# A change to a kernel

A Trainium2 kernel in raw Bass. Each change is traced through the code before it is run; then its result is given, and at the end why.

## The inputs

From the reference program:

~~~python
D_MODEL = 1024
BATCH = 1
SEQ = 512
DEPTH = 2
CHUNK = 64
Q_BLOCK = 128
EPS = 1e-6
D_PLE = 256
D_FF = 2816
A_HEADS = 8
A_KV_HEADS = 2
A_HEAD_DIM = 64
A_WINDOW = 128
A_WINDOW_CHUNKS = A_WINDOW // CHUNK
S5_CH = 256
S5_GROUP = 16
S5_GROUPS = S5_CH // S5_GROUP
S5_STATE = 64
C_HEADS = 8
C_HEAD_DIM = 64
C_Q_RANK = 256
C_KV_RANK = 128
IDX_HEADS = 4
IDX_DIM = 64
TOPK_MAX = 256
D_HEADS = 4
D_HEAD_DIM = 64
EV_WIDTHS = (A_HEADS * A_HEAD_DIM, A_KV_HEADS * A_HEAD_DIM, A_KV_HEADS * A_HEAD_DIM, S5_CH)
EV_IN = A_HEADS * A_HEAD_DIM + 2 * A_KV_HEADS * A_HEAD_DIM + S5_CH
EV_OUT = A_HEADS * A_HEAD_DIM + S5_CH
OD_WIDTHS = (C_Q_RANK, C_KV_RANK, IDX_DIM, IDX_HEADS,
             2 * D_HEADS * D_HEAD_DIM, 2 * D_HEADS * D_HEAD_DIM, 2 * D_HEADS * D_HEAD_DIM)
OD_IN = C_Q_RANK + C_KV_RANK + IDX_DIM + IDX_HEADS + 6 * D_HEADS * D_HEAD_DIM
OD_OUT = C_HEADS * C_HEAD_DIM + 2 * D_HEADS * D_HEAD_DIM
kernel_name = 'hybrid_streaming_encoder'
~~~

The reference program's inputs, by name, type and shape:

~~~text
x: float32 [1, 512, 1024]
p: float32 [2, 1, 512, 256]
norms: float32 [2, 4, 1024]
ffn_w_gate: float32 [2, 2, 1024, 2816]
ffn_w_up: float32 [2, 2, 1024, 2816]
ffn_w_down: float32 [2, 2, 2816, 1024]
ple_w_gate: float32 [2, 1024, 1024]
ple_w_proj: float32 [2, 256, 1024]
ev_w_in: float32 [1, 1024, 1024]
ev_w_out: float32 [1, 768, 1024]
a_sinks: float32 [1, 8]
s5_lam_re: float32 [1, 16, 64]
s5_lam_im: float32 [1, 16, 64]
s5_log_dt: float32 [1, 16]
s5_b_re: float32 [1, 16, 64, 16]
s5_b_im: float32 [1, 16, 64, 16]
s5_c_re: float32 [1, 16, 16, 64]
s5_c_im: float32 [1, 16, 16, 64]
s5_d: float32 [1, 16, 16]
s5_w_glu: float32 [1, 256, 256]
od_w_in: float32 [1, 1024, 1988]
od_w_out: float32 [1, 1024, 1024]
c_q_norm: float32 [1, 256]
c_kv_norm: float32 [1, 128]
c_w_uq: float32 [1, 256, 512]
c_w_uk: float32 [1, 128, 8, 64]
c_w_uv: float32 [1, 128, 8, 64]
c_w_qidx: float32 [1, 256, 256]
d_lam_q1: float32 [1, 64]
d_lam_k1: float32 [1, 64]
d_lam_q2: float32 [1, 64]
d_lam_k2: float32 [1, 64]
d_head_norm: float32 [1, 128]
final_norm: float32 [1024]
~~~

## The kernel

This version passes the check below. Parts that the changes do not touch are left out, as marked.

~~~python
from contextlib import ExitStack
import math
import concourse.bass as bass
from concourse import mybir
F32 = mybir.dt.float32
F32R = mybir.dt.float32r
I32 = mybir.dt.int32
ACT = mybir.ActivationFunctionType
ALU = mybir.AluOpType
AX_X = mybir.AxisListType.X
MULT, ADD, SUB = ALU.mult, ALU.add, ALU.subtract
P = 128
D = 1024
T = 512
FF = 2816
KD = D // P
NF = FF // P
# ... lines 18 to 21 left out
GROUP = 4
# ... lines 23 to 35 left out
S5_J = S5_G // 2
S5_L = 8
# ... lines 38 to 46 stand in the diff
PLE_ORDER = ("P0", "G0", "G1", "G2", "G3", "G4", "P1", "G5", "G6", "G7")
LENGTHS = (FFN_UP + FFN_DOWN, EV_IN, EV_OUT, FFN_UP + FFN_DOWN, len(PLE_ORDER),
           FFN_UP + FFN_DOWN, OD_IN, OD_OUT, FFN_UP + FFN_DOWN, len(PLE_ORDER))
STARTS = tuple(sum(LENGTHS[:i]) for i in range(len(LENGTHS) + 1))
# ... lines 51 to 72 left out
STEPS = ROUNDS + 2
# ... lines 74 to 94 left out
def encoder(nc, A, out):
    with ExitStack() as ctx:
# ... lines 97 to 99 left out
        def sem(name):
            return ctx.enter_context(nc.semaphore(name))
# ... lines 102 to 111 left out
        square, at_square = sb("square", [P, 2, T])
        std, at_std = sb("std", [P, T])
        sumsq, at_sumsq = sb("sumsq", [P, T])
        rstd, _ = sb("rstd", [P, T])
        ident, _ = sb("ident", [P, P])
        ones, _ = sb("ones", [P, P])
# ... lines 118 to 223 left out
        first_sq = over("first_sq", [P, KD, T], free_lo)
# ... lines 225 to 230 left out
        chunk_used = sem("chunk_used")
# ... lines 232 to 235 left out
        const_ready = sem("const_ready")
        h_ready = sem("h_ready")
        x_hi_ready = sem("x_hi_ready")
        x_lo_ready = sem("x_lo_ready")
# ... lines 240 to 246 stand in the diff
        p_loaded = sem("p_loaded")
        p_hi_ready = sem("p_hi_ready")
# ... lines 249 to 255 left out
        end = {n: sem(f"end_{n}") for n in ("square", "sums", "std", "rstd", "diag", "spread",
# ... lines 257 to 259 left out
        fast = {n: sem(f"fast_{n}") for n in (
            "x_gained", "x_normed", "x_sums", "x_hi", "x_ready", "w_sums", "t_hi",
            "t_ready", "product", "copied")}
# ... lines 263 to 291 left out
        def turn_of(first, j, i=0):
            return i + (first + j) // SLOTS
        def split_hi(act, first, j, i=0):
            if isinstance(i, int) and first + 4 * i + j >= CHUNKS:
                return
            slot = slot_of(first, j)
            act.wait_ge(raw_loaded[slot], turn_of(first, j, i) * 16 + 16)
            if not isinstance(i, int) or first + 4 * i + j >= SLOTS:
                act.wait_ge(chunk_used, i * 4 + (first + j - SLOTS + 1))
            act.activation(w_hi[:, slot], raw[:, slot], ACT.Copy).then_inc(hi_ready, 1)
        def split_lo(dve, first, j, i=0):
            if isinstance(i, int) and first + 4 * i + j >= CHUNKS:
                return
            slot = slot_of(first, j)
            dve.wait_ge(hi_ready, i * 4 + (first + j + 1))
# ... lines 307 to 313 stand in the diff
            t4 = t2 + 1 + b % 2
            return {"own": slice(turn, turn + 2), "B11": turn, "B21": turn + 1,
                    "T13": slice((turn + 2), (turn + 4)), "T1": turn + 2, "T3": turn + 3,
                    "T24": slice(t2, t4 + 1, t4 - t2), "T2": t2, "T4": t4,
# ... lines 318 to 320 left out
        def quarter(a, o):
            rows = slice(0, KH) if o == 4 else slice(KH, KD)
# ... lines 323 to 325 left out
        def tiles_before(n, k):
            return KD * (n - 1) + k + 1
# ... lines 328 to 334 stand in the diff
                dve.wait_ge(h_loaded[k // 2], 16)
            dve.scalar_tensor_tensor(out=x_lo[:, k], in0=h[:, k], scalar=gains[:, n, k:k + 1],
                                     in1=x_hi[:, k].bitcast(F32), op0=MULT, op1=SUB)\
               .then_inc(x_lo_ready, 1)
        def reciprocal_root(dve, n):
            dve.wait_ge(std_ready, n + 1)
            dve.reciprocal(rstd[:], std[:]).then_inc(rstd_ready, 1)
            dve.wait_ge(rstd_ready, n + 1)
        def act_low(dve, f, t):
            dve.wait_ge(ffn_sems["act_hi_ready"], t + 1 + NF * f)
            span = slice(t * T, (t + 1) * T)
            dve.tensor_tensor(act_lo[:, span], act_f[:, span], act_hi[:, span].bitcast(F32), SUB)\
               .then_inc(ffn_sems["act_ready"], 1)
        def tiles_split(j):
# ... lines 349 to 354 stand in the diff
                   .then_inc(s["gate_scaled"], 1)
            def up(t):
                dve.wait_ge(chunk_used, first + 2 * t + 2)
                dve.tensor_tensor(t2[:, t % 2], ps[:, PLAIN_BANKS[t][1]], rstd[:], MULT)\
                   .then_inc(s["up_scaled"], 1)
            def plain_product(t):
                dve.wait_ge(s["up_scaled"], t + 1 + NF * f)
                dve.wait_ge(s["silu_done"], t + 1 + NF * f)
                dve.tensor_tensor(act_f[:, t * T:(t + 1) * T], t2[:, t % 2], t1[:, t % 2], MULT)\
                   .then_inc(s["prod_done"], 1)
            def normalised(pair):
                rows = slice(2 * pair, 2 * pair + 2)
                dve.wait_ge(fast["x_gained"], KD * f + 2 * pair + 2)
                dve.tensor_tensor(xn[:, rows], xn[:, rows],
                                  rstd[:].unsqueeze(1).to_broadcast([P, 2, T]), MULT)\
                   .then_inc(fast["x_normed"], 1)
            def weight_sums(i, b):
# ... lines 372 to 378 left out
                dve.wait_ge(fast["w_sums"], counted(3, f, i, b, 1))
                dve.tensor_tensor(w_sum[:, 2], w_sum[:, 0], own[:, 3], ADD)\
                   .then_inc(fast["w_sums"], 1)
                dve.wait_ge(fast["w_sums"], counted(3, f, i, b, 2))
                dve.tensor_tensor(w_sum[:, 3], w_sum[:, 2], own[:, 1], ADD)\
                   .then_inc(fast["w_sums"], 1)
# ... lines 385 to 392 stand in the diff
                slot = slot_of(first, 2 * b)
                at = halves_of(first, b)[("own", "B22")[which]]
                src = raw_half[:, 2 * slot:2 * slot + 2] if which == 0 else raw_half[:, 2 * slot + 3]
                dve.wait_ge(hi_ready, i * 4 + (first + 2 * b + which + 1))
                dve.tensor_tensor(wf_lo[:, at], src, wf_hi[:, at].bitcast(F32), SUB)\
                   .then_inc(split_ready, 1)
            def gate_left(i, b):
                dve.wait_ge(fast["product"], counted(5, f, i, b, 4))
                dve.wait_ge(fast["copied"], counted(4, f, i, b, 1))
                dve.tensor_tensor(t1[:, b % 2, 0:HALF], ps[:, banks_of(b)[1], 0:HALF],
                                  part_sum[:, 0, HALF:], ADD).then_inc(s["gate_scaled"], 1)
            def up_right(i, b):
                dve.wait_ge(fast["copied"], counted(4, f, i, b, 4))
                dve.tensor_tensor(t2[:, b % 2, HALF:], part_sum[:, 3, HALF:], part_sum[:, 1, HALF:],
                                  ADD)
            def up_left(i, b):
                dve.wait_ge(chunk_used, i * 4 + (first + 2 * b + 1))
                dve.tensor_tensor(t2[:, b % 2, 0:HALF], ps[:, banks_of(b)[2], 0:HALF],
                                  part_sum[:, 2, HALF:], ADD).then_inc(s["up_scaled"], 1)
            def product(i, b):
                dve.wait_ge(s["up_scaled"], i * 2 + (b + 1) + NF * f)
                dve.wait_ge(s["silu_done"], i * 2 + (b + 1) + NF * f)
                dve.scalar_tensor_tensor(out=act_f[:, bass.ds((i * 2 + b) * T, T)],
                                         in0=t2[:, b % 2], scalar=-1.0, in1=t1[:, b % 2],
                                         op0=MULT, op1=MULT).then_inc(s["prod_done"], 1)
            def residual_sums():
                done = 4 * f
# ... lines 420 to 426 left out
                dve.wait_ge(fast["x_sums"], done + 1)
# ... lines 428 to 430 left out
                dve.wait_ge(fast["x_sums"], done + 3)
# ... lines 432 to 434 left out
            def residual_lo(o):
                dve.wait_ge(fast["x_hi"], 7 * f + o + 1)
                if o < 4:
                    dst, src, hi = xs_lo[:, o], x_sum[:, o], xs_hi[:, o]
                elif o == 4:
                    dst, src, hi = corner_lo[:], quarter(xn, o), corner_hi[:]
# ... lines 441 to 522 stand in the diff
                if d < GROUP - 1:
                    dve.wait_ge(tile_done, 3 * (2 * q + group) + d + 1)
                else:
                    dve.wait_ge(chunk_used, first + steps * (group + 1))
# ... lines 527 to 555 left out
        def ple_dve(dve, layer, n, first, last=False):
# ... lines 557 to 571 left out
            for j, what in enumerate(PLE_ORDER):
                if what != "G1":
                    split_lo(dve, first, AHEAD + j)
                if what[0] == "G":
# ... lines 576 to 582 left out
                    dve.wait_ge(chunk_used, first + j + 1)
                    if k >= GROUP:
                        dve.wait_ge(chunk_used, first + PLE_ORDER.index("P1") + 1)
# ... lines 586 to 599 left out
        def scale_tile(dve, n, first, j, bank, dsts):
            dve.wait_ge(chunk_used, first + j + 1)
# ... lines 602 to 881 left out
        def od_dve(dve):
# ... lines 883 to 941 left out
            def select(count):
                for number in range(chosen[1], min(chosen[1] + count, STEPS * len(CHOOSING))):
                    chosen[1] += 1
                    b, at = divmod(number, STEPS)
# ... lines 946 to 969 left out
            def mask(u):
# ... lines 971 to 977 left out
                if u >= 3:
                    dve.wait_ge(od_s["turned"], u - 2)
# ... lines 980 to 1028 left out
            def add_part(t):
# ... lines 1030 to 1032 left out
                else:
                    dve.wait_ge(chunk_used, STARTS[7] + 2 * group + 2)
# ... lines 1035 to 1037 left out
            def update(k):
# ... lines 1039 to 1042 left out
                else:
                    dve.wait_ge(chunk_used, STARTS[7] + 4 + 2 * group + 2)
# ... lines 1045 to 1104 left out
            for k in range(KD):
# ... lines 1106 to 1110 left out
                if k == GROUP + 1:
                    split_lo(dve, first, OD_IN + 9)
            gained_lo(dve, 6, KD - 1)
        @block.vector
        def _(dve):
            dve.wait_ge(gains_loaded, 16)
            for k in range(KD):
                gained_lo(dve, 0, k)
# ... lines 1119 to 1124 stand in the diff
            ev_in_dve(dve, 1, STARTS[1])
            ev_dve(dve)
            down_dve(dve, 2, STARTS[2], EV_OUT // 2, 1, 1.0, split=2)
            ffn_up_dve(dve, 1, 2, STARTS[3])
            down_dve(dve, 3, STARTS[3] + FFN_UP, NF // 2, 2, 0.5, lambda v: embedding_lo(v, 0), f=1)
# ... lines 1130 to 1149 left out
        def _(sp):
# ... lines 1151 to 1209 left out
            sp.wait_ge(end["out"], POOL_OUT)
            sp.dma_start(rows[:, 0:POOL_OUT], result[:, 0:POOL_OUT]).then_inc(stored, 16)
# ... lines 1212 to 1225 stand in the diff
                pool.wait_ge(h_ready, tiles_before(n, k))
                if k == 0:
                    pool.wait_ge(ssq_ready, n)
# ... lines 1229 to 1238 stand in the diff
            for dst, name in ((b_re, "s5_b_re"), (b_im, "s5_b_im"), (c0_re, "s5_c_re"),
                              (c0_im, "s5_c_im")):
                pool.dma_start(dst[:], A[name]).then_inc(tab_in, 16)
        def placed_zero(pool):
            pool.wait_ge(chunk_used, STARTS[0] + FFN_UP + NF // 2 + 6)
            pool.memset(placed[:], 0.0).then_inc(tab_zero, 1)
        def ev_pool(pool):
# ... lines 1246 to 1249 left out
            for m in range(NQ):
                if m == 2:
                    pool.wait_ge(chunk_used, STARTS[2])
# ... lines 1253 to 1257 left out
        def load_embedding(pool, layer, segment):
            pool.wait_ge(chunk_used, STARTS[segment + 1] - NF // 2 + 3)
            pool.dma_start(p_raw[:], A["pT"][layer].rearrange("(k p) t -> p k t", p=P))\
                .then_inc(p_loaded, 16)
        def od_pool(pool):
            pool.wait_ge(chunk_used, STARTS[6])
# ... lines 1264 to 1299 left out
        def _(pool):
            pool.memset(eps[:], EPS).then_inc(const_ready, 1)
            pool.memset(ones[:], 1.0).then_inc(const_ready, 1)
            pool.memset(minus[:], -1.0).then_inc(const_ready, 1)
            pool.memset(ident[:], 0.0).then_inc(const_ready, 1)
            pool.wait_ge(const_ready, 4)
# ... lines 1306 to 1312 stand in the diff
            ev_pool(pool)
            sum_squares(pool, 2)
            load_embedding(pool, 0, 3)
            sum_squares(pool, 3)
            sum_squares(pool, 4)
            sum_squares(pool, 5)
# ... lines 1319 to 1323 left out
            for k in range(POOL_OUT):
                pool.tensor_scalar(result[:, k], h[:, k], gains[:, 8, k:k + 1], None, MULT)\
                    .then_inc(end["gained"], 1)
            pool.wait_ge(end["copied"], 1)
            pool.wait_ge(end["gained"], POOL_OUT)
# ... lines 1329 to 1331 left out
        def root(act, n):
            act.wait_ge(ssq_ready, n + 1)
            act.activation(std[:], ps[:, 3 if n in (3, 7) else 4], ACT.Sqrt, bias=eps[:, 0:1],
                           scale=1.0 / D).then_inc(std_ready, 1)
# ... lines 1336 to 1342 left out
        def act_high(act, f, t, first=None):
            span = slice(t * T, (t + 1) * T)
            act.wait_ge(ffn_sems["prod_done"], t + 1 + NF * f)
            if t >= 2:
# ... lines 1347 to 1354 stand in the diff
            def gained(ks):
                if n == 0:
                    act.wait_ge(sum_step, KD - 1)
                for k in ks:
                    act.activation(xn[:, k], h[:, k], ACT.Copy, scale=gains[:, n, k:k + 1])\
                       .then_inc(fast["x_gained"], 1)
            def own_hi(i, b, which):
                slot = slot_of(first, 2 * b)
# ... lines 1363 to 1370 stand in the diff
                    act.wait_ge(chunk_used, i * 4 + (first + 2 * b - 1))
                act.activation(wf_hi[:, at], src, ACT.Copy).then_inc(hi_ready, 1)
# ... lines 1373 to 1380 stand in the diff
                act.activation(wf_hi[:, at], src, ACT.Copy).then_inc(fast["t_hi"], 1)
            def copy_part(i, b, which):
                bank = banks_of(b)[(0, 2, 0, 0)[which]]
                act.wait_ge(fast["product"], counted(5, f, i, b, (1, 2, 3, 5)[which]))
                act.wait_ge(s["up_scaled" if which else "gate_scaled"], i * 2 + b + NF * f)
                act.activation(part_sum[:, which, HALF:], ps[:, bank, 0:HALF],
                               ACT.Copy).then_inc(fast["copied"], 1)
            def silu_left(i, b):
                act.wait_ge(s["gate_scaled"], i * 2 + (b + 1) + NF * f)
                act.activation(t1[:, b % 2, 0:HALF], t1[:, b % 2, 0:HALF], ACT.Silu)
            def silu_right(i, b):
                act.wait_ge(chunk_used, i * 4 + (first + 2 * b + 2))
                act.wait_ge(s["prod_done"], i * 2 + (b - 1) + NF * f)
                act.activation(t1[:, b % 2, HALF:], ps[:, banks_of(b)[0], 0:HALF], ACT.Silu)\
                   .then_inc(s["silu_done"], 1)
            def residual_hi(o):
                if o < 4:
                    act.wait_ge(fast["x_sums"], 4 * f + (1, 3, 3, 4)[o])
                    dst, src = xs_hi[:, o], x_sum[:, o]
                else:
                    if o == 4:
# ... lines 1402 to 1477 stand in the diff
                if f is not None:
                    for t in tiles_split(j):
                        act_high(act, f, t, first)
                if j in early:
                    early[j](act)
            for j in range(steps):
                split_hi(act, first, AHEAD + steps + j)
                if j < GROUP and n < NORMS - 1:
                    gained_hi(act, n, j)
                if after and j == at:
                    after(act)
            if then:
                then(act)
# ... lines 1491 to 1496 stand in the diff
        def ple_act(act, layer, n, first, last=False):
            for j, what in enumerate(PLE_ORDER):
                if what != "G1":
                    split_hi(act, first, AHEAD + j)
# ... lines 1501 to 1518 left out
            if n + 1 < NORMS - 1:
                act.wait_ge(chunk_used, first + len(PLE_ORDER))
# ... lines 1521 to 1552 left out
        def exps(act, i):
            act.wait_ge(ev["bias"], i + 1)
            if i >= 2:
                act.wait_ge(ev["turned"], 2 * (i - 1))
# ... lines 1557 to 1563 left out
        def turned(act, i):
            if i == 0:
                act.wait_ge(tab_moved, 16 * S5_L)
            for kv in range(2):
                act.wait_ge(ev["turned"], 2 * i + kv + 1)
# ... lines 1569 to 1574 left out
        def ev_act(act):
# ... lines 1576 to 1588 left out
            def gate(t):
                act.wait_ge(s5["glu_done"], t + 1)
                if t == 0:
                    act.wait_ge(y_moved, 32)
                act.activation(glu[:, t], ps[:, t], ACT.Sigmoid).then_inc(s5["gate_ready"], 1)
# ... lines 1594 to 1600 left out
        def od_act(act):
# ... lines 1602 to 1623 left out
            def turned(u):
# ... lines 1625 to 1627 left out
                if u < D_UNITS:
                    act.wait_ge(od_s["turned"], u + 1)
# ... lines 1630 to 1636 left out
                act.wait_ge(od_s["turned"], u + 1)
                pair = slice(2 * (u % 2), 2 * (u % 2) + 2)
# ... lines 1639 to 1719 left out
            split_hi(act, first, OD_IN + 4)
            split_hi(act, first, OD_IN + 5)
            c_high(NQ - 1)
            split_hi(act, first, OD_IN + 6)
# ... lines 1724 to 1729 stand in the diff
        @block.scalar
        def _(act):
# ... lines 1732 to 1735 left out
            act.wait_ge(const_ready, 1)
# ... lines 1737 to 1739 left out
            split_hi(act, 0, 0)
# ... lines 1741 to 1747 stand in the diff
            ffn_up_act(act, 0, 0, STARTS[0], split=False)
# ... lines 1749 to 1751 left out
            down_act(act, 1, STARTS[0] + FFN_UP, NF // 2, early={1: angles},
# ... lines 1753 to 1766 left out
            for half in range(2):
                cols = slice(half * T // 2, (half + 1) * T // 2)
                act.wait_ge(h_ready, tiles_before(8, KD - 1) + half)
                act.activation(std[:, cols], h[:, KD - 1, cols], ACT.Square)\
                   .then_inc(end["square"], 1)
# ... lines 1772 to 1776 left out
        def in_chunk(pe, first, j, bank, i=0, n=None, rhs=(x_hi, x_lo), between=None, freed=None,
# ... lines 1778 to 1783 left out
            if n:
                pe.wait_ge(h_ready, tiles_before(n, GROUP))
# ... lines 1786 to 1797 left out
            if rows[-1] == KD - 1:
                last.then_inc(chunk_used, 1)
        def down_chunk(pe, first, j, group, start, stop_, rhs_hi, rhs_lo, i=0, whole=True,
# ... lines 1801 to 1803 left out
            for d in range(GROUP):
                if d in inside:
                    inside[d](pe)
                for row in range(2):
                    b = row * GROUP + d
# ... lines 1809 to 1812 left out
                if stop_ and d < GROUP - 1 and whole:
                    last.then_inc(tile_done, 1)
            last.then_inc(chunk_used, 1)
        def squares(pe, n):
            pe.wait_ge(sum_step, sums_before(n + 1))
            pe.matmul(ps[:, 3 if n in (3, 7) else 4], ones[:], sumsq[:], start=True, stop=True)\
              .then_inc(ssq_ready, 1)
# ... lines 1820 to 1836 stand in the diff
                    cols = slice(k * P, (k + 1) * P)
                    for part, (w, x) in enumerate(((wf_hi, hi), (wf_hi, lo), (wf_lo, hi))):
                        last = pe.matmul(ps[:, bank, 0:HALF], w[:, at, cols], x[:, k],
                                         start=(start and k == 0 and part == 0),
                                         stop=(stop and k == KH - 1 and part == 2),
                                         skip_group_check=True)
                last.then_inc(done, 1)
            def fast_tile(i, b):
                first_bank, left_bank, right_bank = banks_of(b)
# ... lines 1846 to 1875 stand in the diff
            for group in range(2):
# ... lines 1877 to 1892 left out
                if steps > 8:
                    with pe.Fori(0, 2, 1) as i:
                        for j in range(4):
                            at = i * 4 + (1 + j)
# ... lines 1897 to 1906 left out
        def ffn_pe(pe, f, n, first, between={}):
            ffn_up_pe(pe, f, n, first)
            pe.wait_ge(std_ready, n + 1)
            def ready(pe, m):
                pe.wait_ge(ffn_sems["act_ready"], m * 2 + 2 + NF * f)
            down_pe(pe, first + FFN_UP, NF // 2, ready, between)
        def ple_pe(pe, layer, n, first):
            for j, what in enumerate(PLE_ORDER):
                k = int(what[1])
                if what[0] == "P":
                    if k == 0:
                        pe.wait_ge(p_ready, layer + 1)
                        pe.wait_ge(h_ready, tiles_before(n, GROUP - 1))
                    else:
                        pe.wait_ge(ple_term, KD * layer + GROUP)
# ... lines 1922 to 1930 left out
                    last.then_inc(chunk_used, 1)
# ... lines 1932 to 1934 left out
                if k >= GROUP:
                    pe.wait_ge(ple_scaled, KD * layer + k - GROUP + 1)
# ... lines 1937 to 1950 left out
        def s5_turn_pe(pe):
            pe.wait_ge(tab, TAB["inputs"])
            pe.wait_ge(h_ready, tiles_before(1, GROUP - 1))
# ... lines 1954 to 2014 left out
        def turn(pe, i):
# ... lines 2016 to 2022 left out
            for kv in range(2):
# ... lines 2024 to 2026 left out
                last.then_inc(ev["turned"], 1)
# ... lines 2028 to 2040 left out
        def y_part(pe, c, state, last):
            pe.wait_ge(s5["state_ready"], 2)
            for g in range(S5_G):
                j, rows = g // 2, slice(S5_N * (g % 2), S5_N * (g % 2) + S5_N)
                done = pe.matmul(ps[:, 6 + g % 2, j * S5_C:(j + 1) * S5_C],
# ... lines 2046 to 2048 left out
            if last:
                done.then_inc(s5["y_done"], 1)
# ... lines 2051 to 2070 left out
        def od_pe(pe):
# ... lines 2072 to 2087 left out
            def index(b):
# ... lines 2089 to 2138 left out
            def turn(u):
# ... lines 2140 to 2156 left out
                last.then_inc(od_s["turned"], 1)
# ... lines 2158 to 2224 left out
            def out_tile(place, row0, d, bank, done):
                for m in range(2):
# ... lines 2227 to 2234 left out
                    if d == GROUP - 1:
                        last.then_inc(chunk_used, 1)
                if d < GROUP - 1:
                    last.then_inc(done, 1)
# ... lines 2239 to 2288 left out
        def _(pe):
# ... lines 2290 to 2315 left out
            pe.wait_ge(sum_step, sums_before(9) - 2)
# ... lines 2317 to 2343 left out
def layout(np, x):
    g = {k: np.asarray(v) for k, v in x.items()}
    def ffn(i, j):
        gate, up = (_out_tiles(np, g[n][i, j]) for n in ("ffn_w_gate", "ffn_w_up"))
        both = np.stack([gate, up], 1).reshape(-1, P, BLOCKS, P)
        return [both, _row_pairs(np, g["ffn_w_down"][i, j])]
    def ple(i):
        gate = _out_tiles(np, g["ple_w_gate"][i])
# ... lines 2352 to 2404 left out
~~~

## The check

Each version is built for the chip and then run in the instruction-level simulator with its race detector on. The run must end, and the outputs must be finite and agree with the reference within bounds. A version can fail by a data race, a semaphore race, a deadlock, NaN or inf, wrong values, a read of memory that it has not written, or a refusal by the build. The simulator fills memory that was never written with NaN and refuses most reads of bytes that still belong to an earlier tile.

## Change 1, to the kernel above

~~~diff
--- before.py
+++ after.py
@@ -38,9 +38,10 @@
 S5_C = T // S5_L
 S5_T = 2
 FFN_UP, FFN_DOWN = 2 * NF, NF
-PLAIN = 6
+PLAINS = (6, 6, 6, 6)
 PLAIN_BANKS = ((0, 1), (2, 3), (5, 6), (0, 1), (2, 3), (0, 1))
-FAST = NF - PLAIN
+SQUARED = (2, 6)
+FAST_BEFORE = tuple(sum(NF - p for p in PLAINS[:f]) for f in range(4))
 HALF = T // 2
 KH = KD // 2
 EV_IN, EV_OUT, OD_IN, OD_OUT = 8, 6, 16, 8
@@ -240,7 +241,7 @@
         sum_step = sem("sum_step")
         ssq_ready = sem("ssq_ready")
         std_ready = sem("std_ready")
-        first_squared = sem("first_squared")
+        squared = sem("squared")
         rstd_ready = sem("rstd_ready")
         tile_done = sem("tile_done")
         z_ready = sem("z_ready")
@@ -307,7 +308,7 @@
             dve.tensor_tensor(w_lo[:, slot], raw[:, slot], w_hi[:, slot].bitcast(F32), SUB)\
                .then_inc(split_ready, 1)
         def counted(each, f, i, b, n):
-            return i * (2 * each) + (each * (b - PLAIN + FAST * f) + n)
+            return i * (2 * each) + (each * (b - PLAINS[f] + FAST_BEFORE[f]) + n)
         def halves_of(first, b):
             turn = 2 * (first % SLOTS)
             t2 = (turn + 4) % (2 * SLOTS)
@@ -328,7 +329,9 @@
         AFTER = 8
         POOL_OUT = 2
         def sums_before(n):
-            return 0 if n == 0 else KD - 1 + (2 * KD - 1) * (n - 1)
+            return sum(KD - 1 if m == 0 else 2 * KD - 1 - GROUP * (m in SQUARED) for m in range(n))
+        def squares_before(n):
+            return KD + GROUP * SQUARED.index(n)
         def gained_lo(dve, n, k):
             dve.wait_ge(x_hi_ready, KD * n + k + 1)
             if n == 0:
@@ -349,6 +352,8 @@
             return range(2 if j == 0 else 4 + 2 * j, min(6 + 2 * j, NF))
         def ffn_up_dve(dve, f, n, first):
             s = ffn_sems
+            plain = PLAINS[f]
+            pair = plain // 2
             def gate(t):
                 dve.wait_ge(chunk_used, first + 2 * t + 1)
                 dve.tensor_tensor(t1[:, t % 2], ps[:, PLAIN_BANKS[t][0]], rstd[:], MULT)\
@@ -385,8 +390,8 @@
             def sums_lo(i, b, which):
                 at = halves_of(first, b)[("T24", "T13")[which]]
                 src = w_sum[:, 2:4] if which == 0 else w_sum[:, 0:2]
-                opening = isinstance(i, int) and 2 * i + b == PLAIN
-                dve.wait_ge(fast["t_hi"], counted(2, f, i, b, 2 - which if opening else 1 + which))
+                turned = isinstance(i, int) and 2 * i + b < plain + 2
+                dve.wait_ge(fast["t_hi"], counted(2, f, i, b, 2 - which if turned else 1 + which))
                 dve.tensor_tensor(wf_lo[:, at], src, wf_hi[:, at].bitcast(F32), SUB)\
                    .then_inc(fast["t_ready"], 1)
             def own_lo(i, b, which):
@@ -441,82 +446,136 @@
                 else:
                     dst, src, hi = (quarter(a, o) for a in (x_lo, xn, x_hi))
                 dve.tensor_tensor(dst, src, hi.bitcast(F32), SUB).then_inc(fast["x_ready"], 1)
-            def fast_tile(i, b, more=True, down=False):
-                if more:
-                    weight_sums(i, b + 1)
-                    sums_lo(i, b + 1, 0)
+            def opening_tile():
+                weight_sums(pair, 1)
+                gate_left(pair, 0)
+                own_lo(pair, 1, 0)
+                sums_lo(pair, 1, 1)
+                up_right(pair, 0)
+                sums_lo(pair, 1, 0)
+                own_lo(pair, 1, 1)
+                up_left(pair, 0)
+                product(pair, 0)
+            def fast_tile(i, b):
+                weight_sums(i, b + 1)
+                sums_lo(i, b + 1, 0)
                 gate_left(i, b)
-                if more:
-                    own_lo(i, b + 1, 0)
-                if down:
-                    split_lo(dve, first, FFN_UP)
+                own_lo(i, b + 1, 0)
                 up_right(i, b)
-                if more:
-                    sums_lo(i, b + 1, 1)
-                    own_lo(i, b + 1, 1)
-                if down:
-                    split_lo(dve, first, FFN_UP + 1)
-                    for t in range(2):
-                        act_low(dve, f, t)
+                sums_lo(i, b + 1, 1)
+                own_lo(i, b + 1, 1)
                 up_left(i, b)
                 product(i, b)
-            split_lo(dve, first, 2)
-            split_lo(dve, first, 3)
-            if n != 4:
+            def last_tile(i, b):
+                act_low(dve, f, 0)
+                act_low(dve, f, 1)
+                gate_left(i, b)
+                split_lo(dve, first, FFN_UP)
+                up_right(i, b)
+                split_lo(dve, first, FFN_UP + 1)
+                up_left(i, b)
+                product(i, b)
+            def passage_of_six():
+                split_lo(dve, first, 2)
+                split_lo(dve, first, 3)
+                if n != 4:
+                    split_lo(dve, first, 4)
+                if n == 0:
+                    split_lo(dve, first, 5)
+                reciprocal_root(dve, n)
+                gate(0)
+                up(0)
+                normalised(0)
+                normalised(1)
+                if n == 4:
+                    split_lo(dve, first, 4)
+                if n:
+                    split_lo(dve, first, 5)
+                plain_product(0)
+                normalised(2)
+                normalised(3)
+                gate(1)
+                up(1)
+                split_lo(dve, first, 6)
+                plain_product(1)
+                split_lo(dve, first, 7)
+                residual_sums()
+                gate(2)
+                up(2)
+                residual_lo(0)
+                residual_lo(1)
+                plain_product(2)
+                split_lo(dve, first, 8)
+                residual_lo(2)
+                residual_lo(3)
+                split_lo(dve, first, 9)
+                residual_lo(4)
+                gate(3)
+                up(3)
+                split_lo(dve, first, 10)
+                plain_product(3)
+                weight_sums(3, 0)
+                split_lo(dve, first, 11)
+                own_lo(3, 0, 0)
+                gate(4)
+                up(4)
+                sums_lo(3, 0, 1)
+                plain_product(4)
+                gate(5)
+                sums_lo(3, 0, 0)
+                up(5)
+                residual_lo(5)
+                plain_product(5)
+                own_lo(3, 0, 1)
+                residual_lo(6)
+            def passage_of_four():
+                split_lo(dve, first, 2)
+                split_lo(dve, first, 3)
+                reciprocal_root(dve, n)
+                gate(0)
+                up(0)
+                normalised(0)
+                normalised(1)
+                plain_product(0)
+                normalised(2)
+                normalised(3)
                 split_lo(dve, first, 4)
-            if n == 0:
+                residual_sums()
                 split_lo(dve, first, 5)
-            reciprocal_root(dve, n)
-            gate(0)
-            up(0)
-            normalised(0)
-            normalised(1)
-            if n == 4:
-                split_lo(dve, first, 4)
-            if n:
-                split_lo(dve, first, 5)
-            plain_product(0)
-            normalised(2)
-            normalised(3)
-            gate(1)
-            up(1)
-            split_lo(dve, first, 6)
-            plain_product(1)
-            split_lo(dve, first, 7)
-            residual_sums()
-            gate(2)
-            up(2)
-            residual_lo(0)
-            residual_lo(1)
-            plain_product(2)
-            split_lo(dve, first, 8)
-            residual_lo(2)
-            residual_lo(3)
-            split_lo(dve, first, 9)
-            residual_lo(4)
-            gate(3)
-            up(3)
-            split_lo(dve, first, 10)
-            plain_product(3)
-            weight_sums(3, 0)
-            split_lo(dve, first, 11)
-            own_lo(3, 0, 0)
-            gate(4)
-            up(4)
-            sums_lo(3, 0, 1)
-            plain_product(4)
-            gate(5)
-            sums_lo(3, 0, 0)
-            up(5)
-            residual_lo(5)
-            plain_product(5)
-            own_lo(3, 0, 1)
-            residual_lo(6)
-            with dve.Fori(PLAIN // 2, NF // 2 - 1, 1) as i:
+                gate(1)
+                up(1)
+                residual_lo(0)
+                residual_lo(1)
+                plain_product(1)
+                split_lo(dve, first, 6)
+                weight_sums(2, 0)
+                residual_lo(2)
+                residual_lo(3)
+                split_lo(dve, first, 7)
+                residual_lo(4)
+                own_lo(2, 0, 0)
+                gate(2)
+                up(2)
+                sums_lo(2, 0, 1)
+                plain_product(2)
+                gate(3)
+                sums_lo(2, 0, 0)
+                up(3)
+                residual_lo(5)
+                plain_product(3)
+                own_lo(2, 0, 1)
+                residual_lo(6)
+            if plain == 6:
+                passage_of_six()
+            else:
+                passage_of_four()
+            opening_tile()
+            fast_tile(pair, 1)
+            with dve.Fori(pair + 1, NF // 2 - 1, 1) as i:
                 fast_tile(i, 0)
                 fast_tile(i, 1)
             fast_tile(NF // 2 - 1, 0)
-            fast_tile(NF // 2 - 1, 1, more=False, down=True)
+            last_tile(NF // 2 - 1, 1)
         def down_dve(dve, n, first, steps, q, scale, after=None, early={}, beside=(), split=0, f=None):
             def update(k):
                 group, d = divmod(k, GROUP)
@@ -1119,6 +1178,12 @@
                 if k == 0:
                     split_lo(dve, 0, 0)
             split_lo(dve, 0, 1)
+            for k in range(1, KD):
+                dve.wait_ge(squared, k + 1)
+                if k > 1:
+                    dve.wait_ge(sum_step, k - 1)
+                dve.tensor_tensor(sumsq[:], first_sq[:, 0] if k == 1 else sumsq[:],
+                                  first_sq[:, k], ADD).then_inc(sum_step, 1)
             ffn_up_dve(dve, 0, 0, STARTS[0])
             down_dve(dve, 1, STARTS[0] + FFN_UP, NF // 2, 0, 0.5,
                      early=S5_EARLY, beside=S5_BESIDE, f=0)
@@ -1212,14 +1277,6 @@
             sp.wait_ge(stored, 16 * KD // 2)
         def sum_squares(pool, n, between=None):
             done = sums_before(n)
-            if n == 0:
-                for k in range(1, KD):
-                    pool.wait_ge(first_squared, k + 1)
-                    if k > 1:
-                        pool.wait_ge(sum_step, k - 1)
-                    pool.tensor_tensor(sumsq[:], first_sq[:, 0] if k == 1 else sumsq[:],
-                                       first_sq[:, k], ADD).then_inc(sum_step, 1)
-                return
             for k in range(KD - 1 if n == NORMS - 1 else KD):
                 if between and k == GROUP:
                     between(pool)
@@ -1229,10 +1286,15 @@
                     pool.tensor_tensor(sumsq[:], h[:, 0], h[:, 0], MULT).then_inc(sum_step, 1)
                     done += 1
                     continue
-                pool.tensor_tensor(square[:, k % 2], h[:, k], h[:, k], MULT).then_inc(sum_step, 1)
-                pool.wait_ge(sum_step, done + 1)
+                if n in SQUARED and k >= GROUP:
+                    pool.wait_ge(squared, squares_before(n) + k - GROUP + 1)
+                else:
+                    pool.tensor_tensor(square[:, k % 2], h[:, k], h[:, k], MULT)\
+                        .then_inc(sum_step, 1)
+                    done += 1
+                    pool.wait_ge(sum_step, done)
                 pool.tensor_tensor(sumsq[:], sumsq[:], square[:, k % 2], ADD).then_inc(sum_step, 1)
-                done += 2
+                done += 1
                 pool.wait_ge(sum_step, done)
         def s5_loads(pool):
             pool.wait_ge(chunk_used, STARTS[0] + FFN_UP)
@@ -1306,7 +1368,6 @@
             pool.affine_select(out=ident[:], in_=ident[:], compare_op=ALU.not_equal, fill=1.0,
                                base=0, pattern=[[-1, P]], channel_multiplier=1)\
                 .then_inc(const_ready, 1)
-            sum_squares(pool, 0)
             s5_loads(pool)
             sum_squares(pool, 1, placed_zero)
             pool.wait_ge(chunk_used, STARTS[1])
@@ -1347,8 +1408,13 @@
                 act.wait_ge(chunk_used, first - 1)
             act.activation(act_hi[:, span], act_f[:, span], ACT.Copy)\
                .then_inc(ffn_sems["act_hi_ready"], 1)
+        def tile_squared(act, n, k):
+            act.wait_ge(sum_step, sums_before(n) + min(2 * k - 3, k + 2))
+            act.activation(square[:, k % 2], h[:, k], ACT.Square).then_inc(squared, 1)
         def ffn_up_act(act, f, n, first, split=True):
             s = ffn_sems
+            plain = PLAINS[f]
+            pair = plain // 2
             def silu(tile):
                 act.wait_ge(s["gate_scaled"], tile + 1 + NF * f)
                 act.activation(t1[:, tile % 2], t1[:, tile % 2], ACT.Silu).then_inc(s["silu_done"], 1)
@@ -1363,8 +1429,8 @@
                 at = halves_of(first, b)[("own", "B22")[which]]
                 src = raw_half[:, 2 * slot:2 * slot + 2] if which == 0 else raw_half[:, 2 * slot + 3]
                 act.wait_ge(raw_loaded[slot + which], turn_of(first, 2 * b + which, i) * 16 + 16)
-                if isinstance(i, int) and 2 * i + b == PLAIN:
-                    act.wait_ge(chunk_used, first + 2 * PLAIN - (3, 0)[which])
+                if isinstance(i, int) and 2 * i + b == plain:
+                    act.wait_ge(chunk_used, first + 2 * plain - (3, 0)[which])
                 elif which == 0:
                     act.wait_ge(fast["product"], counted(5, f, i, b - 1, 4))
                 else:
@@ -1373,8 +1439,8 @@
             def sums_hi(i, b, which):
                 at = halves_of(first, b)[("T24", "T13")[which]]
                 src = w_sum[:, 2:4] if which == 0 else w_sum[:, 0:2]
-                if isinstance(i, int) and 2 * i + b == PLAIN:
-                    act.wait_ge(chunk_used, first + 2 * PLAIN - (1, 2)[which])
+                if isinstance(i, int) and 2 * i + b == plain:
+                    act.wait_ge(chunk_used, first + 2 * plain - (1, 2)[which])
                 else:
                     act.wait_ge(fast["product"], counted(5, f, i, b - 1, (3, 5)[which]))
                 act.wait_ge(fast["w_sums"], counted(3, f, i, b, (3, 1)[which]))
@@ -1402,76 +1468,121 @@
                         act.wait_ge(fast["x_normed"], 4 * f + 4)
                         dst = corner_hi[:]
                     else:
-                        act.wait_ge(chunk_used, first + 2 * PLAIN)
+                        act.wait_ge(chunk_used, first + 2 * plain)
                         dst = quarter(x_hi, o)
                     src = quarter(xn, o)
                 act.activation(dst, src, ACT.Copy).then_inc(fast["x_hi"], 1)
-            def fast_tile(i, b, more=True, down=False):
+            def opening_tile():
+                copy_part(pair, 0, 0)
+                copy_part(pair, 0, 1)
+                copy_part(pair, 0, 2)
+                own_hi(pair, 1, 0)
+                copy_part(pair, 0, 3)
+                sums_hi(pair, 1, 1)
+                silu_left(pair, 0)
+                sums_hi(pair, 1, 0)
+                own_hi(pair, 1, 1)
+                silu_right(pair, 0)
+            def fast_tile(i, b):
                 copy_part(i, b, 0)
                 copy_part(i, b, 1)
                 copy_part(i, b, 2)
-                if more:
-                    sums_hi(i, b + 1, 0)
-                    own_hi(i, b + 1, 0)
-                if down:
-                    act.wait_ge(fast["product"], counted(5, f, i, b, 4))
-                    split_hi(act, first, FFN_UP)
+                sums_hi(i, b + 1, 0)
+                own_hi(i, b + 1, 0)
                 copy_part(i, b, 3)
-                if more:
-                    sums_hi(i, b + 1, 1)
-                if down:
-                    split_hi(act, first, FFN_UP + 1)
-                    for t in range(2):
-                        act_high(act, f, t)
+                sums_hi(i, b + 1, 1)
                 silu_left(i, b)
-                if more:
-                    own_hi(i, b + 1, 1)
+                own_hi(i, b + 1, 1)
                 silu_right(i, b)
-            if split:
+            def last_tile(i, b):
+                act_high(act, f, 0)
+                act_high(act, f, 1)
+                copy_part(i, b, 0)
+                copy_part(i, b, 1)
+                copy_part(i, b, 2)
+                act.wait_ge(fast["product"], counted(5, f, i, b, 4))
+                split_hi(act, first, FFN_UP)
+                copy_part(i, b, 3)
+                split_hi(act, first, FFN_UP + 1)
+                silu_left(i, b)
+                silu_right(i, b)
+            def passage_of_six():
+                if split:
+                    split_hi(act, first, 2)
+                    split_hi(act, first, 3)
+                if n == 4:
+                    root(act, n)
+                    gained(range(KH))
+                    split_hi(act, first, 4)
+                    gained(range(KH, KD))
+                elif n:
+                    root(act, n)
+                    split_hi(act, first, 4)
+                    gained(range(KD))
+                else:
+                    split_hi(act, first, 4)
+                    split_hi(act, first, 5)
+                    root(act, n)
+                    gained(range(KD))
+                silu(0)
+                if n:
+                    split_hi(act, first, 5)
+                split_hi(act, first, 6)
+                silu(1)
+                split_hi(act, first, 7)
+                for o in range(4):
+                    residual_hi(o)
+                silu(2)
+                split_hi(act, first, 8)
+                split_hi(act, first, 9)
+                residual_hi(4)
+                silu(3)
+                split_hi(act, first, 10)
+                split_hi(act, first, 11)
+                own_hi(3, 0, 0)
+                silu(4)
+                sums_hi(3, 0, 1)
+                silu(5)
+                sums_hi(3, 0, 0)
+                residual_hi(5)
+                own_hi(3, 0, 1)
+                residual_hi(6)
+            def passage_of_four():
                 split_hi(act, first, 2)
                 split_hi(act, first, 3)
-            if n == 4:
+                if n == 4:
+                    gained(range(2))
                 root(act, n)
-                gained(range(KH))
+                gained(range(2 if n == 4 else 0, KH))
                 split_hi(act, first, 4)
                 gained(range(KH, KD))
-            elif n:
-                split_hi(act, first, 4)
-                gained(range(KD))
-                root(act, n)
+                silu(0)
+                split_hi(act, first, 5)
+                for o in range(4):
+                    residual_hi(o)
+                silu(1)
+                split_hi(act, first, 6)
+                residual_hi(4)
+                split_hi(act, first, 7)
+                own_hi(2, 0, 0)
+                silu(2)
+                sums_hi(2, 0, 1)
+                silu(3)
+                sums_hi(2, 0, 0)
+                residual_hi(5)
+                own_hi(2, 0, 1)
+                residual_hi(6)
+            if plain == 6:
+                passage_of_six()
             else:
-                split_hi(act, first, 4)
-                split_hi(act, first, 5)
-                root(act, n)
-                gained(range(KD))
-            silu(0)
-            if n:
-                split_hi(act, first, 5)
-            split_hi(act, first, 6)
-            silu(1)
-            split_hi(act, first, 7)
-            for o in range(4):
-                residual_hi(o)
-            silu(2)
-            split_hi(act, first, 8)
-            split_hi(act, first, 9)
-            residual_hi(4)
-            silu(3)
-            split_hi(act, first, 10)
-            split_hi(act, first, 11)
-            own_hi(3, 0, 0)
-            silu(4)
-            sums_hi(3, 0, 1)
-            silu(5)
-            sums_hi(3, 0, 0)
-            residual_hi(5)
-            own_hi(3, 0, 1)
-            residual_hi(6)
-            with act.Fori(PLAIN // 2, NF // 2 - 1, 1) as i:
+                passage_of_four()
+            opening_tile()
+            fast_tile(pair, 1)
+            with act.Fori(pair + 1, NF // 2 - 1, 1) as i:
                 fast_tile(i, 0)
                 fast_tile(i, 1)
             fast_tile(NF // 2 - 1, 0)
-            fast_tile(NF // 2 - 1, 1, more=False, down=True)
+            last_tile(NF // 2 - 1, 1)
         def down_act(act, n, first, steps, after=None, at=AFTER, split=0, early={}, then=None, f=None):
             for j in range(split, steps):
                 split_hi(act, first, AHEAD + j)
@@ -1491,6 +1602,8 @@
             if n < NORMS - 1:
                 for k in range(min(steps, GROUP), KD):
                     gained_hi(act, n, k)
+                    if n in SQUARED and k >= GROUP:
+                        tile_squared(act, n, k)
         def embedding_hi(act, layer):
             act.wait_ge(p_loaded, 16 * (layer + 1))
             act.activation(p_hi[:], p_raw[:], ACT.Copy).then_inc(p_hi_ready, 1)
@@ -1724,6 +1837,8 @@
             split_hi(act, first, OD_IN + 7)
             for k in range(KD):
                 gained_hi(act, 6, k)
+                if k >= GROUP:
+                    tile_squared(act, 6, k)
                 if k == GROUP:
                     split_hi(act, first, OD_IN + 8)
                     split_hi(act, first, OD_IN + 9)
@@ -1741,7 +1856,7 @@
             for k in range(1, KD):
                 gained_hi(act, 0, k)
             for k in range(KD):
-                act.activation(first_sq[:, k], h[:, k], ACT.Square).then_inc(first_squared, 1)
+                act.activation(first_sq[:, k], h[:, k], ACT.Square).then_inc(squared, 1)
                 if k in (0, 3, 7):
                     split_hi(act, STARTS[0], 1 + k // 3)
             act.wait_ge(const_ready, 5)
@@ -1820,17 +1935,19 @@
         def ffn_up_pe(pe, f, n, first):
             s = ffn_sems
             if n == 4:
-                for rows in (range(KD - 1), range(KD - 1, KD)):
-                    for j in range(2):
-                        in_chunk(pe, first, j, j, n=n, rows=rows)
+                for j in range(2):
+                    in_chunk(pe, first, j, j, n=n, rows=range(KD - 1))
                 squares(pe, n)
-            for j in range(2 if n == 4 else 0, 2 * PLAIN):
+                for j in range(2):
+                    in_chunk(pe, first, j, j, n=n, rows=range(KD - 1, KD))
+            plain = PLAINS[f]
+            for j in range(2 if n == 4 else 0, 2 * plain):
                 t, half = divmod(j, 2)
                 before = [e for e in range(t) if PLAIN_BANKS[e] == PLAIN_BANKS[t]]
                 if before:
                     pe.wait_ge(s[("gate_scaled", "up_scaled")[half]], before[-1] + 1 + NF * f)
                 in_chunk(pe, first, j, PLAIN_BANKS[t][half], n=n if j == 0 else None)
-                if j == (1 if n else 2):
+                if j == (0 if n in SQUARED else 1):
                     squares(pe, n)
             def product(bank, at, hi, lo, start, stop, done):
                 for k in range(KH):
@@ -1846,30 +1963,35 @@
                 at = halves_of(first, b)
                 def mixed(o):
                     return xs_hi[:, o], xs_lo[:, o]
-                def plain(o):
+                def unmixed(o):
                     if o == 4:
                         return corner_hi, corner_lo
                     return quarter(x_hi, o), quarter(x_lo, o)
                 pe.wait_ge(split_ready, i * 4 + (first + 2 * b + 1))
                 pe.wait_ge(fast["x_ready"], 7 * f + 5)
                 pe.wait_ge(s["silu_done"], i * 2 + (b - 1) + NF * f)
-                product(first_bank, at["B11"], *plain(4), True, False, fast["product"])
-                pe.wait_ge(fast["t_ready"], counted(2, f, i, b, 2))
+                product(first_bank, at["B11"], *unmixed(4), True, False, fast["product"])
+                turned = isinstance(i, int) and 2 * i + b < plain + 2
+                pe.wait_ge(fast["t_ready"], counted(2, f, i, b, 1 if turned else 2))
                 pe.wait_ge(s["up_scaled"], i * 2 + (b - 1) + NF * f)
                 product(right_bank, at["T1"], *mixed(0), True, False, fast["product"])
+                if turned:
+                    pe.wait_ge(fast["t_ready"], counted(2, f, i, b, 2))
                 pe.wait_ge(fast["copied"], counted(4, f, i, b, 1))
                 product(first_bank, at["T2"], *mixed(1), False, False, fast["product"])
                 pe.wait_ge(fast["x_ready"], 7 * f + 6)
                 pe.wait_ge(s["gate_scaled"], i * 2 + (b - 1) + NF * f)
-                product(left_bank, at["B21"], *plain(5), True, True, fast["product"])
+                product(left_bank, at["B21"], *unmixed(5), True, True, fast["product"])
                 pe.wait_ge(fast["copied"], counted(4, f, i, b, 3))
                 product(first_bank, at["T3"], *mixed(2), False, False, fast["product"])
                 pe.wait_ge(split_ready, i * 4 + (first + 2 * b + 2))
                 product(right_bank, at["B22"], *mixed(3), False, True, chunk_used)
                 pe.wait_ge(fast["x_ready"], 7 * f + 7)
                 pe.wait_ge(fast["copied"], counted(4, f, i, b, 4))
-                product(first_bank, at["T4"], *plain(6), False, True, chunk_used)
-            with pe.Fori(PLAIN // 2, NF // 2, 1) as i:
+                product(first_bank, at["T4"], *unmixed(6), False, True, chunk_used)
+            fast_tile(plain // 2, 0)
+            fast_tile(plain // 2, 1)
+            with pe.Fori(plain // 2 + 1, NF // 2, 1) as i:
                 fast_tile(i, 0)
                 fast_tile(i, 1)
         def down_pe(pe, first, steps, ready, between={}, tiles=None, inside={}):
~~~

### Trace

1. Hunks in order.
   - `PLAIN`/`FAST` become `PLAINS`, `SQUARED`, `FAST_BEFORE`; `first_squared` becomes `squared`.
   - `counted`, `sums_before` and the new `squares_before` change semaphore targets.
   - DVE: `turned` order for `t_hi`, `opening_tile`, `last_tile`, two passages, and the n = 0 adds into `sumsq`.
   - Pool: loses the n = 0 adds, and for n = 2, 6 takes tiles 4..7 of `square` from ACT.
   - ACT: `tile_squared`, `opening_tile`, `last_tile`, and an earlier `root`.
   - PE: `squares` moves, the `t_ready` wait is split, and tiles 6 and 7 are peeled.

2. Constants. `PLAINS` is (6, 6, 6, 6), so `plain == 6` holds for every f and `passage_of_four` never runs. `FAST_BEFORE` is (0, 16, 32, 48), the old `FAST * f`. For tile 6, `counted(2, f, 3, 0, n)` gives 12 + 2(-6 + 16f) + n = n + 32f. Tile 7 follows at n + 2 + 32f. Counts agree.

3. `sum_step` totals. For n = 2 the Pool makes one increment at k = 0, two each at k = 1..3 (reaching 7), and one each at k = 4..7 (reaching 11). `sums_before` adds 15 - 4 = 11. For n = 8, `sums_before(8)` = 7 + 105 - 8 = 104; the loop over seven tiles adds 13, giving 117. PE's final wait is `sums_before(9) - 2` = 119 - 2 = 117. Exact.

4. Can ACT overwrite a `square` slot the Pool still reads? `min(2 * k - 3, k + 2)` gives 5, 7, 8, 9 for k = 4..7. The prior readers are the adds of k = 2 (step 5), 3 (7), 4 (8) and 5 (9). Each wait is exactly the reader's increment, so that closes. In the other direction the Pool waits on `squares_before(n) + k - GROUP + 1`: 9..12 for n = 2 and 13..16 for n = 6. ACT supplies 8 at the start, then four per norm: `down_act` with n = 2 starts at k = 3 and squares only k >= 4, and the od loop squares 4..7. All increments of `squared` are ACT's, in FIFO order.

5. Could `tile_squared` deadlock? At k = 4 ACT needs Pool step 5, so h tiles 0..2. In od, DVE at `k == GROUP + 1` waits for the split ACT issues after `tile_squared(act, 6, 4)`; the tiles needed there are earlier ones. The Pool's first tile waits `ssq_ready, n`, which earlier norms supply. The part of `gained_hi` that waits for h is left out; the printed Pool wait on `h_ready` covers tiles 0..2 only.

6. n = 0 adds on DVE. k = 1 waits `squared` 2; k = 7 waits `squared` 8 and `sum_step` 6. Every in-place add therefore sees its predecessor complete. ACT reaches `squared` 8 after only the splits of chunks 1, 2, 3, whose slots need no `chunk_used`. DVE's `split_lo(dve, 0, 1)` is fed after k = 0. PE runs chunks 0 and 1 and then `squares`, needing `sum_step` 7. ACT's splits 4 and 5 need `chunk_used` 1 and 2, both before `squares`, so there is no cycle. The Pool's n = 1 increments begin only after `ssq_ready` 1, hence after step 7; two engines increment `sum_step` without a semaphore race. `gained` still waits `sum_step, KD - 1`.

7. Earlier `squares` and `root`. For n = 2, 6 PE sums after chunk 0; the Pool needs nothing from chunk 1. ACT has split 2 and 3 before `root`, and `ssq_ready` does not depend on split 4. For n = 4 the ones-matmul goes to bank 4 while banks 0 and 1 hold open groups. The Trainium skill's PSUM page makes `first_mm` clear bits per bank and quadrant, so a different bank leaves the open groups intact. The final row then closes both groups and increments `chunk_used`.

8. Order of turned tiles. For tiles 6 and 7 ACT issues `sums_hi(…, 1)` and then `sums_hi(…, 0)`; DVE waits `2 - which`, so T13 takes count 1 and T24 count 2. PE waits count 1 before T1 and count 2 before T2. For (3, 2), 2·3 + 2 = 8 is not below 8, so the normal order resumes, and PE in its loop waits 2. Middle and last tiles agree.

9. Overwrites in `opening_tile`. Tile 7's own pair waits product 4 of tile 6 (B21 read). T13 waits product 5 (T3 read). T24 waits product 3: T2 is free, and `t4 = t2 + 1 + b % 2` alternates. B22's index is in left-out lines; its wait is first + 13, the previous B22.

10. Deadlock in `opening_tile`. DVE's `sums_lo(pair, 1, 1)` now precedes `up_right(pair, 0)`. ACT reaches the matching `sums_hi` after `copy_part(pair, 0, 3)`, which needs product 5; PE reaches that with `copied` 3 and no help from `up_right`. `silu_left` needs `gate_left`, already issued. `own_hi(pair, 1, 1)` needs chunk first + 13. Every wait has an earlier source.

11. `last_tile` split slots. Chunk FFN_UP waits product 4; chunk FFN_UP + 1 follows `copy_part(…, 3)`, which waits product 5. Those waits survive the move.

12. `act_high(0)` and `act_high(1)` now precede `copy_part(…, 0)`. Their data needs only `prod_done` 1 and 2 (+ 22f), long met, and DVE's `act_low` waits `act_hi_ready`, which ACT raises first. Does `act_hi[:, 0:1024]` or `act_lo` share bytes with the mixed inputs or corner that tile 21 still reads? Formerly product 5 of tile 21 was awaited beforehand. The allocation lines are left out. For t >= 2 the code waits `chunk_used, first - 1`; for t < 2 it states no such wait. No printed line shows an overlap, but the order product 5 gave is gone.

13. Names. `unmixed` replaces the local `plain(o)`, so the integer `plain` is not shadowed. `pair` in `normalised` is its own parameter. Printed uses of `PLAIN` and `first_squared` are all replaced.

14. Weighing. Counts, buffer reuse and wait order close everywhere printed. The riskiest new access printed is ACT's write of `square[:, k % 2]`, closed by `act.wait_ge(sum_step, sums_before(n) + min(2 * k - 3, k + 2))`. The residual doubt is the placement of `act_hi` and `act_lo` in step 12, which would show as a data race. The forecast is that the version passes.

Verdict before the run: it passes the check (chance of passing: 69 in 100).

### Result

The version failed with a data race.

~~~text
RaceCondition: Single-core race (core 0)
READ(ones) without proper synchronization with prior op WRITE(ones) which is Pool instruction #6, but this READ is only synchronized with Pool instructions through #5.
Prior Instruction I-3754 :  PL Memset out=[dt.float32@ones_set:[[128, 128], [1, 128]]] mode=Const constant=1065353216  update:S[const_ready]++1
Current Instruction I-6869 :  PE Matmult wait:S[sum_step]>=7 out=[dt.float32@ps_set+2048:[[4096, 128], [1, 512]]] in=[dt.float32@sumsq_set:[[512, 128], [1, 512]], dt.float32@ones_set:[[128, 128], [1, 128]]] start_tensor_calc=True stop_tensor_calc=True tile_size=(128, 128) tile_position=(0, 0)  update:S[ssq_ready]++1
~~~

## Trying a fix

The message's current instruction is the PE matmul in `squares(pe, 0)`: it waits for `sum_step` 7 and reads `ones`. Pool instruction #6 is `pool.memset(ones[:], 1.0)`, which is ordered only by `const_ready`. Before the change all seven n = 0 adds were Pool's, issued after that memset, so `sum_step` 7 also covered `ones`. The new DVE loop `for k in range(1, KD)` supplies those seven increments, while `sum_squares(pool, 0)` is removed, so the wait no longer reaches Pool #6. A repair can give PE its own wait on Pool's constants. Count 2 covers `ones`; count 5 adds `ident`, restoring the whole order lost. `squares` is the place, before the first reader. ACT already waits for 5 before `ffn_up_act`; later norms are again summed by Pool.

~~~diff
--- before.py
+++ after.py
@@ -1930,4 +1930,6 @@
             last.then_inc(chunk_used, 1)
         def squares(pe, n):
+            if n == 0:
+                pe.wait_ge(const_ready, 5)
             pe.wait_ge(sum_step, sums_before(n + 1))
             pe.matmul(ps[:, 3 if n in (3, 7) else 4], ones[:], sumsq[:], start=True, stop=True)\
~~~

The four memsets and `affine_select` give `const_ready` exactly five increments, so the wait leaves none of those uncounted and orders PE after Pool #6. Pool reaches the fifth through its own wait for 4, with nothing from PE, so no cycle arises and no space is taken. The remaining risk is a fault hidden behind this first one, chiefly the earlier `act_high` writes in `last_tile`, whose allocation is left out. Passing is still the likelier outcome. Chance of passing: 77 in 100.

The patched version passed the check.

The run confirms that the added wait cures the race and that no second fault stops the check; the patched version was not run on a chip. Count 5 asks more than `ones` needs, since it also covers `ident`, and gives up no part of the change. That no PE read of `ones` precedes `squares(pe, 0)` rests on left-out lines. No other printed place needs mending.

## Why change 1 failed

The rule is the Trainium skill's: engines run in parallel and synchronize only through semaphores, so a count orders only what its raiser did or waited for. Before the change Pool also passed `pool.wait_ge(const_ready, 4)` ahead of its adds. ACT's `squared` brings DVE only `act.wait_ge(const_ready, 1)`, which covers `eps`; `act.wait_ge(const_ready, 5)` follows all eight squares.

The chip has the same missing order, so PE could read `ones` early. Whether it ever does was not run.

The trace in hindsight. Step 6 went wrong. It checked `sumsq` ("Every in-place add therefore sees its predecessor complete") and cycles, but took `sum_step` 7 to mean the same whichever engine raises it. The places to look were printed: `sum_squares(pool, 0)`, removed from after the constants, and `ones[:]` as an operand in `squares`, whose only printed wait was on `sum_step`.

Step 14's "Counts, buffer reuse and wait order close everywhere printed" was therefore false. Step 6 also misplaces two splits: ACT splits chunk 0 before the squares and chunk 3 only after the eighth, so `squared` 8 follows the splits of chunks 0, 1 and 2. Its finding of no cycle does not change.

The recounts of steps 2, 3, 4 and 8 hold: 32f offsets, 11, 104, 117, and reader steps 5, 7, 8, 9. Step 12's doubt about `act_hi` and `act_lo` is not touched by the repair; the patched version passed, so the check found no such race.

To carry over. When an edit moves a semaphore's increments to another engine, list what the old engine had read, written or waited for before them, and check that everything each waiter then reads or overwrites, such as constants set by that engine, is still ordered.
